# A change to a kernel

A Trainium2 kernel in raw Bass. Each change is traced through the code before it is run; then its result is given, and at the end why.

## The inputs

From the reference program:

~~~python
D_MODEL = 2048
BATCH = 1
SEQ = 256
DEPTH = 1
CHUNK = 64
PLE_DIM = 256
DN_HEADS = 16
DN_HEAD_DIM = 128
DN_WIDTH = DN_HEADS * DN_HEAD_DIM
SHORT_CONV = 4
CONV_CH = D_MODEL
CONV_KERNEL = 31
N_BRANCHES = 2
EPS = 1e-6
IN_SIZES = (3 * DN_WIDTH,
            DN_WIDTH,
            DN_HEADS,
            DN_HEADS,
            2 * CONV_CH,
            CONV_CH,
            N_BRANCHES * D_MODEL)
IN_COLS = sum(IN_SIZES)
DEPTH_2 = 2
N_MEM = 256
N_A_LAYERS = DEPTH_2 // 2
N_B_LAYERS = DEPTH_2 - N_A_LAYERS
HEAD_DIM = 128
MIX_WIDTH = D_MODEL
MEM_HEADS = 4
MEM_WIDTH = MEM_HEADS * HEAD_DIM
BRANCH_WIDTH = MIX_WIDTH - MEM_WIDTH
POOL_WINDOWS = (2, 4, 8, 16)
N_POOL_GROUPS = len(POOL_WINDOWS)
POOL_GROUP = BRANCH_WIDTH // N_POOL_GROUPS
MOBA_HEADS = BRANCH_WIDTH // HEAD_DIM
MOBA_BLOCK = 256
MOBA_TOPK = 3
Q_CHUNK = 64
IN_WIDTH = 2 * BRANCH_WIDTH + 2 * MEM_WIDTH
DEEPNORM_ALPHA = (2 * DEPTH_2) ** 0.25
DEEPNORM_BETA = (8 * DEPTH_2) ** -0.25
LN_EPS = 1e-5
def setup_inputs(seed=0):
    out = dict(first_inputs(seed))
    for name, value in second_inputs(seed + 1).items():
        if name != "x":
            out[name + "_2"] = value
    return out
def setup_inputs(seed=0):
    import zlib
    import numpy as np
    out = dict(_drawn_inputs(seed))
    spreads = {}
    factors = {'b_gate': 8.0,
     'b_dw': 3.751,
     'ln_g': 2.9,
     'ln_b': 8.0,
     'pool_scale_2': 23.804,
     'g_dn_out': 2.844,
     'mem_2': 3.883,
     'w_mem_kv_2': 3.765}
    for name, (base, spread) in spreads.items():
        noise = np.random.default_rng([zlib.crc32(name.encode()), seed]).standard_normal(out[name].shape)
        drawn = base * np.exp(spread * noise) if base else spread * noise
        out[name] = __import__('jax').numpy.asarray(drawn.astype(out[name].dtype))
    for name, factor in factors.items():
        out[name] = (out[name] * factor).astype(out[name].dtype)
    return out
~~~

## The kernel

This version passes the check below. Parts that the changes do not touch are left out, as marked.

~~~python
from contextlib import ExitStack
import numpy as np
import concourse.bass as bass
from concourse import mybir
F32 = mybir.dt.float32
F32R = mybir.dt.float32r
ALU = mybir.AluOpType
ACT = mybir.ActivationFunctionType
AX = mybir.AxisListType
P = 128
D = 2048
S = 256
TT = S // P
KC = D // P
NB = 512
# ... lines 16 to 18 left out
HEADS = 16
# ... lines 20 to 27 left out
COL_A, COL_BA, COL_B = 0, 4 * D, 4 * D + 2 * HEADS
COL_GATE_B = COL_B + 4 * D
# ... lines 30 to 41 left out
BLK_IN1 = BLK_KV + 6
BLK_OUT1 = BLK_IN1 + 8
BLK_END = BLK_OUT1 + 4
IN_ORDER = (0, 1, 2, 6, 3, 4, 5, 7)
CH_GPRE, CH_LNG, CH_LNB, CH_BDW = 0, 16, 32, 48
# ... lines 47 to 53 stand in the diff
GROUP = 4
EX_VB, EX_KEND, EX_ZS, EX_KQ, EX_END = 0, S, S + P, 2 * S + P, 3 * S + P
def shape_constants():
    i = np.arange(P)
    level5 = -1.0 * ((i[:, None] // 64 == i[None, :] // 64) & (i[:, None] // 32 % 2 == 1) & (i[None, :] // 32 % 2 == 0))
    parts = [np.eye(P), i[:, None] <= i[None, :], np.ones((P, P)), level5]
    return np.ascontiguousarray(np.concatenate([np.asarray(x, np.float32) for x in parts], axis=1))
def pool_bands():
    s = np.arange(S)
    out = np.zeros((S, len(POOL_WINDOWS), S), np.float32)
    for g, w in enumerate(POOL_WINDOWS):
# ... lines 65 to 72 left out
def program(nc, t, out, ctx):
    w_in = t["w_in"][0].rearrange("(k p) n -> p k n", p=P)
# ... lines 75 to 79 left out
    tokens = lambda a: a.rearrange("(t p) n -> p t n", p=P)
    gc_rows = nc.dram_tensor("gc_rows", (TT * HEADS, P), F32, kind="Internal").ap()
    gate_a_dram = nc.dram_tensor("gate_a_tanh", (S, D), F32, kind="Internal").ap()
    gate_b_dram = nc.dram_tensor("gate_b_tanh", (S, D), F32, kind="Internal").ap()
# ... lines 84 to 88 left out
    spot = [17 * kib]
    def sb(name, shape, dt=F32):
        h = nc.alloc_sbuf_tensor_at(name, shape, dt, offset=spot[0])
        spot[0] += (4 * int(np.prod(shape[1:])) + 31) // 32 * 32
        assert spot[0] <= nc.sbuf_usable_end
        return h
    def region(size):
        at = spot[0]
# ... lines 97 to 101 left out
    in_hi = sb("in_hi", [P, KC, S], F32R)
    in_lo = sb("in_lo", [P, KC, S], F32R)
# ... lines 104 to 106 left out
    at_b = spot[0]
    ub_hi = sb("ub_hi", [P, KC, S], F32R)
    ub_lo = sb("ub_lo", [P, KC, S], F32R)
    const = sb("const", [P, K_END])
    chan = sb("chan", [P, CH_END])
    head_all = sb("head_all", [P, HEADS, 12])
    half_g = sb("half_g", [P, P])
    small = sb("small", [P, 64])
    x_rms = small[:, 4:4 + TT]
    eps_col = sb("eps_col", [P, 1])
    halfpow = sb("halfpow", [P, 8])
    pool_eps = sb("pool_eps", [P, 12])
    at_g = spot[0]
# ... lines 120 to 127 stand in the diff
    sgl = sb("sgl", [P, 16, 32])
    dt_b = sb("dt_b", [P, HEADS])
    alog_b = sb("alog_b", [P, HEADS])
    gcT = sb("gcT", [TT * HEADS, P])
    baT = sb("baT", [2 * HEADS, S])
    spot[0] = at_b
# ... lines 134 to 139 left out
    spot[0] = at_g
# ... lines 141 to 153 left out
    assert spot[0] <= nc.sbuf_usable_end
    spot[0] = at_a
# ... lines 156 to 162 left out
    assert spot[0] <= at_a + 16 * kib
    spot[0] = at_a + 16 * kib
# ... lines 165 to 170 left out
    assert spot[0] <= at_a + 28 * kib
    spot[0] = at_a + 28 * kib
    kq4 = sb("kq4", [P, GROUP, 2, P])
    assert spot[0] <= at_b
    spot[0] = at_b
# ... lines 176 to 180 left out
    assert spot[0] <= at_b + 32 * kib
    spot[0] = at_g
# ... lines 183 to 185 left out
    spot[0] = at_b
    zb = sb("zb", [P, KC, S])
    ub = sb("ub", [P, KC, S])
    spot[0] = at_a
    mem_hi = sb("mem_hi", [P, KC, S], F32R)
    mem_lo = sb("mem_lo", [P, KC, S], F32R)
    spot[0] = at_a
# ... lines 193 to 196 left out
    spot[0] = at_a
# ... lines 198 to 201 left out
    assert spot[0] <= at_b
    spot[0] = at_a
    ln_b0 = sb("ln_b0", [P, D])
    spot[0] = at_a
    ln_vec_a = sb("ln_vec_a", [P, 2, D])
    spot[0] = at_b
    mo = sb("mo", [P, TT, D])
    xr = sb("xr", [P, TT, D])
    spot[0] = at_g
    mixf = sb("mixf", [P, TT, D])
    spot[0] = at_g
# ... lines 213 to 215 left out
    vec = sb("vec", [P, D])
    spot[0] = at_v
    gat_a = sb("gat_a", [P, 2, TT, NB])
    spot[0] = at_v
    mem_tok = sb("mem_tok", [P, 2, TT, NB])
    spot[0] = at_v
    bands = sb("bands", [P, TT, len(POOL_WINDOWS), S])
    at_s = spot[0]
    spot[0] = at_v
    pool_w_odd = sb("pool_w_odd", [P, 3, PG])
    spot[0] = at_v
    qT1 = sb("qT1", [P, MOBA_HEADS, S])
    mask = sb("mask", [P, 3 * P])
    spot[0] = at_s
# ... lines 230 to 232 left out
    spot[0] = at_s
    gat_b = sb("gat_b", [P, 2, TT, NB])
    spot[0] = at_s
# ... lines 236 to 243 left out
    assert spot[0] <= nc.sbuf_usable_end
    spot[0] = at_s
# ... lines 246 to 251 left out
    spot[0] = at_s + 4096
# ... lines 253 to 257 left out
    assert spot[0] <= nc.sbuf_usable_end
    pool_w = [pool_w_even, pool_w_odd]
    pairs = [nc.alloc_psum_tensor(f"pair{i}", [P, TT, NB], F32) for i in range(2)]
    QA, QB, RA, RB = (nc.alloc_psum_tensor(n, [P, NB], F32) for n in ("QA", "QB", "RA", "RB"))
    ident, triu = const[:, K_ID:K_ID + P], const[:, K_TRI:K_TRI + P]
    ones = const[:, K_ONE:K_ONE + P]
    level5 = const[:, K_LVL5:K_LVL5 + P]
    def both(x):
        return x.unsqueeze(1).broadcast_to([P, TT, P])
    sem = nc.alloc_semaphore
    w_loaded = [sem(f"w_loaded{u}") for u in range(UNITS)]
    hi_ready = [sem(f"hi_ready{u}") for u in range(UNITS)]
# ... lines 270 to 276 stand in the diff
             "z_tanh", "z_gated", "qkv_cols", "conv_filled", "cw_staged", "head_staged", "conv_tanh", "silu_done",
             "qkv_tokens", "tok_ready", "norms_summed", "pool_a", "scal_ready", "tok_scaled", "kq_cols", "kq_ready",
             "decay_diff", "decay_exp", "decay_ready", "kk_done", "ap_ready",
             "ap_stored", "sv_loaded", "sv_copied", "sv_step", "t_stored", "t_loaded", "tt_zeroed", "ap_loaded", "vbk_loaded", "zs_loaded",
             "rule_on_pe", "rule_on_act", "rule_on_dve", "pool_b", "og_ready", "og_cols", "oa_hi_done", "oa_lo_done",
# ... lines 282 to 297 left out
    def reach(eng, which, value):
        if not isinstance(value, int) or value > 0:
            eng.wait_ge(which, value)
    def load_unit(sp, blk, u, src):
        reach(sp, lo_ready[u], UK * blk)
        sp.dma_start(raw[:, u], src).then_inc(w_loaded[u], 16)
    def load_heads(sp, blk, base, h):
        for u in range(UNITS):
            reach(sp, lo_ready[u], UK * blk)
            for g in range(4):
                sp.dma_start(raw[:, u, :, g * P:(g + 1) * P],
                             w_in[:, u * UK:(u + 1) * UK, bass.ds(base + g * D + h * P, P)]).then_inc(w_loaded[u], 16)
# ... lines 310 to 336 left out
    def pe_block(pe, blk, parity, hi, lo, between=None):
        for q in range(KC):
            u = q // UK
            if q == 0:
                reach(pe, psum_free, blk - 1)
            pe.wait_ge(lo_ready[u], UK * blk + q % UK + 1)
            for tile in range(TT):
                o = pairs[parity][:, tile]
                xh, xl = hi[:, q, tile * P:(tile + 1) * P], lo[:, q, tile * P:(tile + 1) * P]
                wh, wl = w_hi[:, u % 2, q % UK], w_lo[:, u % 2, q % UK]
                pe.matmul(o, xh, wh, start=(q == 0), stop=False)
                pe.matmul(o, xh, wl, start=False, stop=False)
                mm = pe.matmul(o, xl, wh, start=False, stop=(q == KC - 1))
                if tile == TT - 1 and q == KC - 1:
                    mm.then_inc(psum_ready, 1)
                elif tile == TT - 1:
                    mm.then_inc(chunk_used, 1)
                if between:
                    between(2 * q + tile)
# ... lines 356 to 363 left out
    EVENLY = tuple(range(1, 2 * KC, 2))
    def dve_block(dve, blk, between=None, pieces_after=EVENLY):
        for hs in range(2 * KC):
            if between:
                between(hs)
            if hs in pieces_after:
                b, p = ahead(blk, pieces_after.index(hs), 1)
                if not isinstance(b, int) or b < BLK_END:
                    lo_piece(dve, b, p)
    def keys_pe(pe, h, hs):
        if hs == 3:
            pe.wait_ge(psum_free, BLK_A + h + 1)
            reach(pe, s["tok_ready"], h)
            for c in range(3):
                bank = QB[:, 0:S] if c == 2 else QA[:, c * S:(c + 1) * S]
                for tile in range(TT):
                    mm = pe.transpose(bank[:, tile * P:(tile + 1) * P], proj[:, tile, c * P:(c + 1) * P], ident)
            mm.then_inc(s["qkv_cols"], 1)
        if hs == 19:
            pe.wait_ge(s["silu_done"], h + 1)
            for tile in range(TT):
                for c in range(3):
                    mm = pe.transpose((QA, QB)[tile][:, c * P:(c + 1) * P], conv[:, c, tile * P:(tile + 1) * P], ident)
            mm.then_inc(s["qkv_tokens"], 1)
    def keys_act(act, h, par, hs):
        if hs == 0:
# ... lines 390 to 392 left out
            act.activation(proj[:, 0], pairs[par][:, 0], ACT.Copy, scale=x_rms[:, 0:1])
            act.activation(proj[:, 1], pairs[par][:, 1], ACT.Copy, scale=x_rms[:, 1:2]).then_inc(psum_free, 1)
        if hs == 1:
            act.wait_ge(psum_free, BLK_A + h + 1)
            act.activation(z_th[:, :, :], proj[:, :, 3 * P:4 * P], ACT.Tanh, scale=0.5).then_inc(s["z_tanh"], 1)
        if hs == 5:
# ... lines 399 to 401 left out
            for c in range(3):
                ins = act.activation(conv[:, c], conv_in[:, c, 0:S], ACT.Copy, scale=cw[:, 0, c:c + 1])
            ins.then_inc(tap_done, 1)
        if hs == 14:
            act.wait_ge(tap_done, SHORT * h + SHORT)
            act.activation(conv_th[:, :, :], conv[:, :, :], ACT.Tanh, scale=0.5).then_inc(s["conv_tanh"], 1)
        if hs == 20:
            act.wait_ge(s["qkv_tokens"], h + 1)
            reach(act, s["tok_scaled"], h)
            act.activation(tok[:, 0].rearrange("p c n -> p (c n)"), QA[:, 0:3 * P], ACT.Copy)
# ... lines 412 to 421 left out
    def keys_pool(pool, h, par):
# ... lines 423 to 427 left out
        taps = chan[:, CH_SHORT:CH_LONG].rearrange("p (k c h) -> p k c h", k=SHORT, c=3)
# ... lines 429 to 442 left out
    def keys_dve(dve, h, par, hs):
# ... lines 444 to 447 left out
        if hs == 4:
            dve.wait_ge(s["qkv_cols"], h + 1)
            dve.tensor_copy(conv_in[:, 0:2, SHORT - 1:SHORT - 1 + S], QA[:, :].rearrange("p (c n) -> p c n", c=2))
            dve.tensor_copy(conv_in[:, 2, SHORT - 1:SHORT - 1 + S], QB[:, 0:S]).then_inc(s["conv_filled"], 1)
        if hs in (7, 10, 13):
# ... lines 453 to 457 left out
        if hs == 12:
            dve.wait_ge(s["z_gated"], h + 1)
            reach(dve, s["ap_stored"], 32 * (h - 1))
            dve.tensor_tensor(ex[:, par, EX_ZS:EX_ZS + S].rearrange("p (t n) -> p t n", t=TT), z2[:, :, :], both(half_g[:, :]),
# ... lines 462 to 466 left out
    def scores_pe(pe, h, par, hs):
        if hs == 6:
            pe.wait_ge(s["tok_scaled"], h + 1)
            reach(pe, s["ap_ready"], h)
            for tile in range(TT):
                for c in range(3):
                    mm = pe.transpose((RA, RB)[tile][:, c * P:(c + 1) * P], scaled[:, tile, c], ident)
# ... lines 474 to 530 left out
    def all_heads_stored(eng):
        eng.wait_ge(s["ap_stored"], 32 * HEADS)
# ... lines 533 to 547 left out
    def solve_dve(dve, n):
        j, last = divmod(n, 2)
        rows, after = j + 1, SUB - 1 - j
        part = RB[:, S:S + rows * after].rearrange("p (r i) -> p r i", r=rows)
# ... lines 552 to 574 left out
    def t_in_sp(sp, g, k):
# ... lines 576 to 578 left out
        for b in range(P // SUB):
            rows = slice(SUB * b, SUB * (b + 1))
# ... lines 581 to 591 left out
    def zs_in(eng, g):
        eng.dma_start(zs4[:, :, :, :].rearrange("p h t n -> p h (t n)"), head_rows(ex_dram, g, EX_ZS, EX_KQ)).then_inc(s["zs_loaded"], 16)
# ... lines 594 to 605 left out
    def rule_pe(pe, g, hs):
# ... lines 607 to 622 left out
        for tile, at in ((0, 7), (1, 17)):
# ... lines 624 to 645 left out
        if hs == 13:
# ... lines 647 to 653 left out
            for h in range(GROUP):
                mm = pe.matmul(four_of(QA)[:, h], qk_of(h, 0), vn[:, h], start=True, stop=True)
# ... lines 656 to 669 left out
    def oa_pe(pe, g, hs):
        if hs == 1:
# ... lines 672 to 674 left out
            for c in range(2):
                for m in range(2):
                    for tile in range(TT):
                        mm = pe.transpose((QA, QB)[c][:, m * S + tile * P:m * S + (tile + 1) * P], o_t[:, tile, 2 * c + m], ident)
                mm.then_inc(s["og_cols"], 1)
    def rule_act(act, g, hs):
        for tile, at in ((0, 8), (1, 18)):
# ... lines 682 to 685 left out
            if hs == at + 2:
                act.wait_ge(*step(f"z_done{tile}", g))
                reach(act, *step(*(("v_done0", g) if tile else ("v_done1", g - 1))))
                act.activation(zneg[64:P].rearrange("p h n -> p (h n)"), RB[64:P, :], ACT.Copy, scale=-1.0).then_inc(s["rule_on_act"], 1)
# ... lines 690 to 693 left out
        if hs == 16:
            act.wait_ge(*step("qs1_done", g))
            reach(act, *step("o_ready1", g - 1))
            for h in range(GROUP):
                ins = act.activation(oq[:, h], four_of(RB)[:, h], ACT.Copy, scale=head_all[:, GROUP * g + h, 7:8])
# ... lines 699 to 703 left out
    def oa_act(act, g, hs):
        if hs == 2:
            if g == 1:
                act.wait_ge(s["ubz_stored"], 16 * KC)
            for c in range(2):
                act.wait_ge(s["og_cols"], 2 * g + c + 1)
                at = GROUP * g + 2 * c
                act.activation(oa_hi[:, at:at + 2].rearrange("p k n -> p (k n)"), (QA, QB)[c][:, :], ACT.Copy).then_inc(s["oa_hi_done"], 1)
# ... lines 712 to 723 left out
    def rule_dve(dve, g, hs):
# ... lines 725 to 734 left out
        for tile, at in ((0, 12), (1, 22)):
# ... lines 736 to 742 left out
        if hs == 14:
            dve.wait_ge(*step("o_done0", g))
            reach(dve, s["og_cols"], 2 * g)
            dve.tensor_copy(o_t[:, 0], four_of(QA)).then_inc(s["rule_on_dve"], 1)
# ... lines 747 to 769 left out
    def oa_dve(dve, g, hs):
        if hs == 3:
            if g == 1:
                dve.wait_ge(s["gate_a_stored"], 16 * KC)
            for c in range(2):
                dve.wait_ge(s["oa_hi_done"], 2 * g + c + 1)
                at = GROUP * g + 2 * c
                dve.tensor_tensor(oa_lo[:, at:at + 2].rearrange("p k n -> p (k n)"), (QA, QB)[c][:, :],
# ... lines 778 to 782 left out
    def group_sp(sp, j):
        reach(sp, s["gate_biased"], j)
        sp.dma_start(bg[:, :], t["b_gate"][0:1, bass.ds(j * P, P)].rearrange("a n -> (a n)").partition_broadcast(P))\
          .then_inc(s["bg_loaded"], 16)
    def group_out_sp(sp, j):
        sp.wait_ge(s["b_tanh"], j + 1)
        sp.dma_start(tokens(gate_a_dram)[:, :, bass.ds(j * P, P)], bth[:, :, 2]).then_inc(s["gate_a_stored"], 16)
    def group_pe(pe, j, par, hs):
        if hs == 5:
            pe.wait_ge(s["glu_ready"], j + 1)
            reach(pe, s["b_cols_taken"], j)
            for n, src in enumerate((glu2, z2b)):
                for tile in range(TT):
                    mm = pe.transpose(QA[:, n * S + tile * P:n * S + (tile + 1) * P], src[:, tile], ident)
            mm.then_inc(s["b_cols"], 1)
    def group_act(act, j, par, hs):
        if hs == 0:
            act.wait_ge(psum_ready, BLK_B + j + 1)
            reach(act, s["glu_ready"], j)
            act.activation(bproj[:, 0], pairs[par][:, 0], ACT.Copy, scale=x_rms[:, 0:1])
            act.activation(bproj[:, 1], pairs[par][:, 1], ACT.Copy, scale=x_rms[:, 1:2]).then_inc(psum_free, 1)
        if hs == 1:
            act.wait_ge(s["gate_biased"], j + 1)
            reach(act, s["gate_a_stored"], 16 * j)
            act.activation(bth[:, :, :, :].rearrange("p t c n -> p t (c n)"), bproj[:, :, P:NB], ACT.Tanh, scale=0.5)\
               .then_inc(s["b_tanh"], 1)
        if hs == 5:
            act.wait_ge(s["b_cols"], j + 1)
            reach(act, s["u_ready"], j - 1)
            act.activation(upad[:, par, LONG - 1:LONG - 1 + S], QA[:, 0:S], ACT.Copy, scale=0.5)
            reach(act, s["ubz_stored"], 16 * (j - 1))
            act.activation(ubz[:, par, 0], QA[:, S:2 * S], ACT.Copy, scale=0.25)\
               .then_inc(s["b_cols_taken"], 1)
        if 8 <= hs < 8 + 2 * POOL_TAPS and hs % 2 == 0:
# ... lines 817 to 822 left out
            act.activation(tap[:, n % 2], upad[:, par, k:k + S], ACT.Copy, scale=cwl[:, k:k + 1])\
               .then_inc(tap_ready[n % 2], 1)
    def group_pool(pool, j, par):
        reach(pool, s["u_summed"], j)
        reach(pool, s["pool_taps"], (POOL_TAPS - 1) * j)
        taps = chan[:, CH_LONG:CH_END].rearrange("p (k g) -> p k g", g=KC)
        pool.tensor_copy(cwl[:, LONG:LONG + 1], chan[:, bass.ds(CH_BDW + j, 1)])
# ... lines 830 to 839 left out
    def group_dve(dve, j, par, hs):
# ... lines 841 to 851 left out
        if 6 <= hs < 6 + DVE_TAPS:
            k = hs - 6
            src, a = upad[:, par, k:k + S], taps_sum[:, (k % 2) * S:(k % 2 + 1) * S]
            if k == 0:
# ... lines 856 to 861 left out
                dve.tensor_scalar(a, src, cwl[:, 0:1], cwl[:, LONG:LONG + 1], ALU.mult, ALU.add).then_inc(long_tap[0], 1)
            elif k == 1:
                dve.tensor_scalar(a, src, cwl[:, 1:2], None, ALU.mult).then_inc(long_tap[1], 1)
            else:
                n = (DVE_TAPS + 1 - k % 2) // 2
                dve.wait_ge(long_tap[k % 2], n * j + k // 2)
                dve.scalar_tensor_tensor(a, src, cwl[:, k:k + 1], a, ALU.mult, ALU.add).then_inc(long_tap[k % 2], 1)
# ... lines 869 to 898 left out
    BANKS = (QA, QB, RA, RB)
    def turn_pe(pe, base, src, first_wait, groups=range(KC // 2)):
        for g in groups:
            first_wait(g)
            reach(pe, s["turned_lo"], base + g - 3)
            for k in (2 * g, 2 * g + 1):
                for tile in range(TT):
                    mm = pe.transpose(BANKS[(base + g) % 4][:, (k % 2) * S + tile * P:(k % 2) * S + (tile + 1) * P],
                                      src(tile, k), ident)
            mm.then_inc(s["turned"], 1)
    def turn_act(act, base, hi, scale=None, factor=1.0, groups=range(KC // 2)):
        for g in groups:
            act.wait_ge(s["turned"], base + g + 1)
            if scale is None:
                ins = act.activation(hi[:, 2 * g:2 * g + 2].rearrange("p k n -> p (k n)"), BANKS[(base + g) % 4][:, :], ACT.Copy, scale=factor)
            else:
                for k in range(2):
                    ins = act.activation(hi[:, 2 * g + k], BANKS[(base + g) % 4][:, k * S:(k + 1) * S], ACT.Copy,
                                         scale=scale[:, 2 * g + k:2 * g + k + 1])
            ins.then_inc(s["turned_hi"], 1)
    def turn_dve(dve, base, hi, lo, scale=None, factor=1.0, groups=range(KC // 2)):
        for g in groups:
            dve.wait_ge(s["turned_hi"], base + g + 1)
            if scale is None:
                ins = dve.scalar_tensor_tensor(lo[:, 2 * g:2 * g + 2].rearrange("p k n -> p (k n)"), BANKS[(base + g) % 4][:, :], factor,
                                               hi[:, 2 * g:2 * g + 2].rearrange("p k n -> p (k n)").bitcast(F32),
                                               ALU.mult, ALU.subtract)
            else:
                for k in range(2):
                    ins = dve.scalar_tensor_tensor(lo[:, 2 * g + k], BANKS[(base + g) % 4][:, k * S:(k + 1) * S],
                                                   scale[:, 2 * g + k:2 * g + k + 1], hi[:, 2 * g + k].bitcast(F32),
# ... lines 930 to 949 stand in the diff
        sp.wait_ge(s["gc_stored"], 16)
        sp.wait_ge(s["head_ready"], 1)
# ... lines 952 to 966 stand in the diff
        for k in range(KC):
            pe.matmul(RA[0:2 * HEADS, 0:S], ba_hi[:, k], in_hi[:, k], start=(k == 0), stop=False)
            pe.matmul(RA[0:2 * HEADS, 0:S], ba_lo[:, k], in_hi[:, k], start=False, stop=False)
            mm = pe.matmul(RA[0:2 * HEADS, 0:S], ba_hi[:, k], in_lo[:, k], start=False, stop=(k == KC - 1))
        mm.then_inc(s["ba_done"], 1)
    def decays_turn_pe(pe):
        pe.wait_ge(s["baT_copied"], 1)
        for tile in range(TT):
            mm = pe.transpose(RB[:, tile * 2 * HEADS:(tile + 1) * 2 * HEADS], baT[:, tile * P:(tile + 1) * P],
                              ident[0:2 * HEADS, 0:2 * HEADS])
        mm.then_inc(s["ba_done"], 1)
    def decays_pe(pe):
        pe.wait_ge(s["sg_g"], 1)
        pe.matmul(QA[:, 0:2 * HEADS], triu, sgl[:, 15], start=True, stop=True)
        pe.matmul(QB[:, 0:2 * HEADS], ones, sgl[:, 15], start=True, stop=True).then_inc(s["gc_done"], 1)
# ... lines 982 to 990 stand in the diff
        act.activation(ba_hi[:, :, :], ba_raw[:, :, :], ACT.Copy).then_inc(s["ba_split"], 1)
        for tile in range(TT):
            reach(act, s["x_ss"], tile)
            act.activation(x_squares[:, :], x_tok[:, tile], ACT.Square, accum_out=small[:, tile:tile + 1])\
               .then_inc(s["x_ss"], 1)
    def decays_act(act):
        v = lambda i: sgl[:, i]
        act.wait_ge(s["ba_out"], 1)
        act.activation(v(2), v(1), ACT.Exp, scale=-1.0).then_inc(s["sg_a"], 1)
        act.wait_ge(s["ba_in"], 80)
        act.activation(v(14)[:, 0:HEADS], alog_b[:, :], ACT.Exp).then_inc(s["sg_a"], 1)
        act.activation(v(13), v(7), ACT.Tanh, scale=0.5).then_inc(s["sg_a"], 1)
        act.wait_ge(s["sg_exp"], 1)
        act.activation(v(5), v(3), ACT.Ln).then_inc(s["sg_a"], 1)
        act.wait_ge(s["gc_copied"], 2)
# ... lines 1006 to 1009 left out
    def start_pool(pool):
# ... lines 1011 to 1014 left out
        pool.memset(conv_in[:, :, 0:SHORT - 1], 0.0).then_inc(s["pads_ready"], 1)
        pool.wait_ge(s["pads_ready"], 1)
        pool.wait_ge(s["x_ss"], TT)
        pool.tensor_scalar(small[:, 2:4], small[:, 0:2], 1.0 / D, EPS, ALU.mult, ALU.add).then_inc(s["x_rms"], 1)
# ... lines 1019 to 1028 stand in the diff
           .then_inc(s["ba_lo_ready"], 1)
    def decays_dve(dve):
        n = [0]
        def then(ins):
            n[0] += 1
# ... lines 1034 to 1040 left out
        dve.wait_ge(s["ba_in"], 80)
        dve.wait_ge(s["x_rms"], 2)
        for tile in range(TT):
            bank = RB[:, tile * 2 * HEADS:(tile + 1) * 2 * HEADS]
            dve.tensor_scalar(w(7)[:, tile], bank[:, 0:HEADS], x_rms[:, tile:tile + 1], None, ALU.mult)
            ins = dve.scalar_tensor_tensor(w(0)[:, tile], bank[:, HEADS:2 * HEADS], x_rms[:, tile:tile + 1], dt_b[:, :],
                                           ALU.mult, ALU.add)
        then(ins)
        dve.tensor_scalar(v(12), v(0), 0.0, None, ALU.max)
        dve.scalar_tensor_tensor(v(1), v(0), -1.0, v(0), ALU.mult, ALU.max).then_inc(s["ba_out"], 1)
        then(dve.tensor_scalar(half_g[:, :], half_g[:, :], 0.5 * float(P) ** 0.5, None, ALU.mult))
# ... lines 1052 to 1054 left out
        then(dve.tensor_scalar(v(4), v(3), -1.0, None, ALU.add))
        then(dve.tensor_scalar(v(6), v(4), 0.0, None, ALU.is_equal))
        then(dve.tensor_tensor(v(8), v(4), v(6), ALU.add))
        then(dve.reciprocal(v(9), v(8)))
        then(dve.tensor_tensor(v(10), v(9), v(2), ALU.mult))
        dve.wait_ge(s["sg_a"], 4)
        then(dve.tensor_tensor(v(11), v(10), v(5), ALU.mult))
        then(dve.tensor_tensor(v(8), v(6), v(2), ALU.mult))
        then(dve.tensor_tensor(v(11), v(11), v(8), ALU.add))
        then(dve.tensor_tensor(v(11), v(11), v(12), ALU.add))
# ... lines 1065 to 1070 left out
        dve.tensor_copy(v(0), QA[:, 0:2 * HEADS]).then_inc(s["gc_copied"], 1)
        dve.wait_ge(s["gc_copied"], 1)
        dve.tensor_copy(hv[:, 2], w(0))
        dve.tensor_tensor(v(1), QB[:, 0:2 * HEADS], v(0), ALU.subtract).then_inc(s["gc_copied"], 1)
        dve.wait_ge(s["gcT_done"], 1)
        dve.tensor_copy(gcT[:, :], QA[0:TT * HEADS, 0:P]).then_inc(s["gc_copied"], 1)
        dve.wait_ge(s["sg_a"], 6)
        dve.tensor_scalar(hv[:, 4], hv[:, 3], -1.0, None, ALU.mult).then_inc(s["head_ready"], 1)
    def ready(eng, blk):
        eng.wait_ge(psum_ready, blk + 1)
        eng.wait_ge(psum_free, blk)
# ... lines 1082 to 1084 left out
    cols = lambda n: slice(n * NB, (n + 1) * NB)
# ... lines 1086 to 1090 left out
    MEM_TURNS = {BLK_Y + 6: (0, 12), BLK_Y + 7: (4, 14)}
    X_TURNS = {BLK_MEM_V0: (0, TURN_X1), BLK_MEM1: (1, TURN_X2)}
    LN0 = 32 * (BLK_Y + 2 - BLK_GB)
    def norm_b_pe(pe, at):
        at -= LN0
        if 2 <= at < 6:
# ... lines 1097 to 1099 left out
            for j in range(4 * c, 4 * c + 4):
                mm = pe.matmul(QA[:, 0:S], ones, ub[:, j], start=(j == 0), stop=(j == KC - 1))
# ... lines 1102 to 1109 left out
    def norm_b_act(act, at):
        at -= LN0
        if at == 6:
            act.wait_ge(s["var_done"], 1)
            act.activation(mub[:, :], QA[:, 0:S], ACT.Copy, scale=1.0 / D).then_inc(s["mean_ready"], 1)
# ... lines 1115 to 1119 left out
        if at == 18:
            act.wait_ge(s["var_done"], 5)
            act.activation(rsb[:, :], QB[:, 0:S], ACT.Sqrt, scale=1.0 / D, bias=eps_col[:, :]).then_inc(s["mean_ready"], 1)
        if at >= 22 and (at - 22) % 8 == 0 and at < 22 + 32:
            c = (at - 22) // 8
            act.wait_ge(s["ln_scaled"], c + 1)
            for j in range(4 * c, 4 * c + 4):
                ins = act.activation(ub[:, j], ub[:, j], ACT.Identity, scale=chan[:, CH_LNG + j:CH_LNG + j + 1],
                                     bias=chan[:, CH_LNB + j:CH_LNB + j + 1])
            ins.then_inc(s["ln_affine"], 1)
        if at >= 24 and (at - 24) % 8 == 0 and at < 24 + 32:
# ... lines 1131 to 1133 left out
            act.activation(sqb[:, c % 2], ub[:, 4 * c:4 * c + 4], ACT.Tanh, scale=0.5).then_inc(s["ln_tanh"], 1)
# ... lines 1135 to 1178 left out
    def attention(at, step):
        for blk, first, n in ATT_AT.values():
            p, hs = divmod(at - 32 * (blk - BLK_GB), PERIOD)
            for second in (True, False):
                if at >= 32 * (blk - BLK_GB) and 0 <= p - second < n:
                    step(first + p - second, hs, second)
# ... lines 1185 to 1188 left out
    def attend_pe(pe, i, hs, second):
        q, k, v, causal, to = ATTEND[i]
        if second and hs == 1:
            pe.wait_ge(s["probs_ready"], i + 1)
            reach(pe, s["probT_ready"], i)
            for tile in range(TT):
                at, keys = score_span(causal, tile)
                for c in range(at, at + keys, P):
                    mm = pe.transpose(RB[:, c:c + P], sc[:, c:c + P], ident)
            mm.then_inc(s["probs_turned"], 1)
        if second and hs == 4:
            pe.wait_ge(s["probT_ready"], i + 1)
            reach(pe, s["att_ready"], i)
            for tile in range(TT):
                at, keys = score_span(causal, tile)
                n = keys // P
                for key in range(n):
                    mm = pe.matmul(QA[:, tile * P:(tile + 1) * P], probT[:, at + key * P:at + (key + 1) * P], v(key),
# ... lines 1207 to 1223 left out
    def attend_act(act, i, hs, second):
        to = ATTEND[i][4]
        mx, sums, inv = st[:, 48:50], st[:, 50:52], st[:, 52:54]
        if second and hs == 4:
            act.wait_ge(s["attended"], i + 1)
            act.wait_ge(s["sums_inverted"], i + 1)
            for tile in range(TT):
                ins = act.activation(mo[:, tile, to:to + P], QA[:, tile * P:(tile + 1) * P], ACT.Copy, scale=inv[:, tile:tile + 1])
# ... lines 1232 to 1275 left out
    def heads_pe(pe, n, stage, hs, blk):
        if hs in (2, 4):
# ... lines 1278 to 1282 left out
            for m in range(2):
                for tile in range(TT):
                    c = (2 * r + m) * P
                    mm = pe.transpose(QB[:, m * S + tile * P:m * S + (tile + 1) * P], stage[:, tile, c:c + P], ident)
# ... lines 1287 to 1296 left out
        if hs in (2, 4):
# ... lines 1298 to 1302 left out
    RMS = {BLK_OUT: (0, 1.0 / D, EPS, 1.0), BLK_PLE: (1, 0.25 / D, EPS, 0.5)}
# ... lines 1304 to 1397 left out
    def pool_pe(pe, blk, hs):
        if blk == POOL_BLK and hs >= 4 and hs % 4 == 0 and hs < 28:
# ... lines 1400 to 1404 left out
            for m in range(2):
                c = 2 * r + m
                for tile in range(TT):
                    first = tile * P
# ... lines 1409 to 1436 left out
    OWN = {BLK_OUT0: (TURN_M0, mo, "mixed_ready", 0, 0.5), BLK_KV: (TURN_H1, xr, "ln_done", 0, 1.0),
           BLK_OUT1: (TURN_M1, mo, "mixed_ready", 4, 0.5)}
    OWN_AT = {0: 1, 3: 2, 7: 3, 11: 4, 15: 5, 19: 6, 23: 7}
    def own_pe(pe, blk, g):
        base, src, what, per, _ = OWN[blk]
        turn_pe(pe, base, whole(src), lambda g: pe.wait_ge(s[what], per + g // 2 + 1), range(g, g + 1))
# ... lines 1443 to 1445 left out
        turn_dve(dve, OWN[blk][0], in_hi, in_lo, factor=OWN[blk][4], groups=range(g, g + 1))
    def beside_pe(pe, blk, hs):
        at = 32 * (blk - BLK_GB) + hs
# ... lines 1449 to 1457 left out
        if blk in Y_TURNS and hs == 4:
            n, base = Y_TURNS[blk]
            turn_pe(pe, base, whole(mixf), lambda g: pe.wait_ge(s["mix_ready"], n + 1), range(2 * n, 2 * n + 2))
        if blk in MEM_TURNS and hs in MEM_AT:
            first, base = MEM_TURNS[blk]
# ... lines 1463 to 1468 left out
        if blk in X_TURNS and hs >= 12 and hs % 2 == 0 and hs < 28:
            g = (hs - 12) // 2
            n, base = X_TURNS[blk]
            turn_pe(pe, base, whole(xr), lambda g: pe.wait_ge(s["x_added"], 4 * n + g // 2 + 1), range(g, g + 1))
# ... lines 1473 to 1520 left out
    def beside_act(act, blk, hs):
        at = 32 * (blk - BLK_GB) + hs
# ... lines 1523 to 1536 left out
        if BLK_GB <= done < BLK_GB + 4 and hs in (4, 9):
            n = done - BLK_GB
            if hs == 4:
                act.wait_ge(psum_free, done + 1)
                act.activation(gst[:, n % 2], gst[:, n % 2], ACT.Tanh, scale=0.5).then_inc(s["gb_tanh"], 1)
            else:
                act.wait_ge(s["gb_tanh"], n + 1)
                reach(act, s["gb_stored"], 16 * n)
                act.dma_start(tokens(gate_b_dram)[:, :, cols(n)], gst[:, n % 2]).then_inc(s["gb_stored"], 16)
# ... lines 1546 to 1551 left out
        if blk in MEM_TURNS and hs in MEM_AT:
            first, base = MEM_TURNS[blk]
# ... lines 1554 to 1583 left out
        if blk == BLK_PLE and hs == 2:
            act.wait_ge(s["e_done"], 1)
            act.activation(pT[:, :, :].rearrange("p k n -> p (k n)"), QA[:, :], ACT.Copy).then_inc(s["pT_ready"], 1)
# ... lines 1587 to 1599 left out
    def ple_act(act, done, hs):
        n = done - BLK_PLE
        if hs == 0:
# ... lines 1603 to 1605 left out
            for tile in range(TT):
                ins = act.activation(stage0[:, tile], pairs[done % 2][:, tile], ACT.Tanh, scale=0.5)
# ... lines 1608 to 1621 left out
    def beside_dve(dve, blk, hs):
        at = 32 * (blk - BLK_GB) + hs
# ... lines 1624 to 1626 left out
        if BLK_GB <= done < BLK_GB + 4 and hs == 0:
# ... lines 1628 to 1632 left out
            for tile in range(TT):
                ins = dve.scalar_tensor_tensor(gst[:, n % 2, tile], pairs[done % 2][:, tile], x_rms[:, tile:tile + 1],
# ... lines 1635 to 1661 left out
        if blk in Y_TURNS and hs == 4:
            n, base = Y_TURNS[blk]
            turn_dve(dve, base, in_hi, in_lo, factor=0.5, groups=range(2 * n, 2 * n + 2))
        if blk in MEM_TURNS and hs in MEM_AT:
            first, base = MEM_TURNS[blk]
            g = first + MEM_AT.index(hs)
            turn_dve(dve, base, mem_hi, mem_lo, groups=range(g, g + 1))
# ... lines 1669 to 1677 left out
        if blk in X_TURNS and hs >= 12 and hs % 2 == 0 and hs < 28:
            g = (hs - 12) // 2
            turn_dve(dve, X_TURNS[blk][1], in_hi, in_lo, groups=range(g, g + 1))
# ... lines 1681 to 1719 left out
    def tail_dve(dve):
        for blk in range(BLK_GB, BLK_END):
            before_dve(dve, blk)
            dve_block(dve, blk, lambda hs: beside_dve(dve, blk, hs))
# ... lines 1724 to 1730 left out
    def tail_pool(pool):
        def load(to, src, done):
            pool.dma_start(to, src).then_inc(s[done], 16)
# ... lines 1734 to 1736 left out
        row_of = lambda a: a.partition_broadcast(P)
        mem = lambda c: load(mem_tok[:, c % 2], tokens(t["mem_2"][0])[:, :, cols(c)], f"mem_loaded{c % 2}")
        gate_a = lambda n: load(gat_a[:, n % 2], tokens(gate_a_dram)[:, :, cols(n)], f"gat_loaded{n % 2}")
        gate_b = lambda n: load(gat_b[:, n % 2], tokens(gate_b_dram)[:, :, cols(n)], f"gat_loaded{n % 2}")
        def reload(to, i, c):
            half = slice(c * KC // 2, (c + 1) * KC // 2)
            pool.dma_start(to[:, half], ubz_dram[half, :, i].rearrange("k p n -> p k n")).then_inc(s["ubz_loaded"], 16)
        load(vec[:, :], row_of(t["b_gate"][0, D:2 * D]), "vec_loaded")
# ... lines 1745 to 1747 left out
        after(gate_a_stored=16 * KC)
# ... lines 1749 to 1758 left out
        after(ubz_loaded=32)
        for c in range(2):
            reload(zb, 0, c)
        after(ub_hi_done=4, ln_gated=4)
        after(gb_stored=64)
# ... lines 1764 to 1775 left out
        load(xr[:, :, :], tokens(t["x"][0]), "vec_loaded")
        after(turned=TURN_MEM + 8)
        load(vec[:, :], row_of(t["g_post"][0]), "vec_loaded")
        rms_pool(pool, 0)
        after(mo_scaled=4)
        load(vec[:, :], row_of(t["g_ple"][0]), "vec_loaded")
        load(p_tok[:, :, :], tokens(t["p"][0, 0]), "vec_loaded")
# ... lines 1783 to 1786 left out
        after(mo_scaled=8)
# ... lines 1788 to 1795 left out
        after(pool_done=POOLED + 4)
# ... lines 1797 to 1799 left out
        after(pool_done=POOLED + 4, ln_gain=4)
        load(mask[:, :], t["causal_mask"], "vec_loaded")
        after(mixed_ready=8, attended=len(ATTEND))
# ... lines 1803 to 1805 left out
    SOURCES = [(w_in, COL_GATE_B + n * NB) for n in range(4)]
# ... lines 1807 to 1812 left out
    assert len(SOURCES) == BLK_END - BLK_GB
    def tail_sp(sp):
        for blk, (w, col) in enumerate(SOURCES, BLK_GB):
# ... lines 1816 to 1832 left out
        for c in range(4):
            sp.wait_ge(s["ln_done"], 4 + c + 1)
            sp.dma_start(tokens(out)[:, :, cols(c)], xr[:, :, cols(c)]).then_inc(s["out_stored"], 16)
# ... lines 1836 to 1838 left out
    def _(sp):
# ... lines 1840 to 1859 left out
            if j == 14:
                solve_out_sp(sp)
            if j == 15:
                t_in_sp(sp, 0, 1)
                t_in_sp(sp, 0, 0)
# ... lines 1865 to 1872 stand in the diff
                turn(eng)
            if hs == (14 if turn else 5):
                then(eng)
        return between
    def beside(parts):
# ... lines 1878 to 1880 left out
        return between
    @block.tensor
    def _(pe):
        keys = lambda h, par, hs: keys_pe(pe, h, hs)
# ... lines 1885 to 1892 stand in the diff
        heads(2, 1)
        with pe.Fori(4, HEADS, 2) as h:
            for i in range(2):
                heads(h, i)
        pe_block(pe, BLK_B, 0, in_hi, in_lo, beside([(scores, HEADS - 2, 0), (keys, HEADS - 1, 1)]))
        pe_block(pe, BLK_B + 1, 1, in_hi, in_lo, beside([(scores, HEADS - 1, 1), (group, 0, 0)]))
        groups = lambda j, i: pe_block(pe, BLK_B + j + i, i, in_hi, in_lo, beside([(group, j + (i - 1), 1 - i)]))
# ... lines 1900 to 1906 left out
    def _(act):
# ... lines 1908 to 1913 left out
        act_block(act, 0, decays_beside(decays_first_act, decays_act, act))
        act.wait_ge(s["x_rms"], 2)
# ... lines 1916 to 1935 left out
    def _(dve):
        keys = lambda h, par, hs: keys_dve(dve, h, par, hs)
        scores = lambda h, par, hs: scores_dve(dve, h, par, hs)
        group = lambda j, par, hs: group_dve(dve, j, par, hs)
# ... lines 1940 to 1946 stand in the diff
        heads = lambda h, i: dve_block(dve, h + i, beside([(scores, h + (i - 2), i), (keys, h + (i - 1), 1 - i)]))
        heads(2, 0)
        heads(2, 1)
        with dve.Fori(4, HEADS, 2) as h:
            for i in range(2):
                heads(h, i)
        dve_block(dve, BLK_B, beside([(scores, HEADS - 2, 0), (keys, HEADS - 1, 1)]))
        dve_block(dve, BLK_B + 1, beside([(scores, HEADS - 1, 1), (group, 0, 0)]))
# ... lines 1955 to 1957 left out
                if 0 <= n < SOLVE_STEPS:
                    solve_dve(dve, n)
        for j in range(2, KC):
            dve_block(dve, BLK_B + j, beside([(group, j - 1, 1 - j % 2), (solve, BLK_B + j, 0)]))
# ... lines 1962 to 1969 stand in the diff
        with pool.Fori(3, HEADS - 1, 2) as h:
            for i in range(2):
                keys_pool(pool, h + i, 1 - i)
        keys_pool(pool, HEADS - 1, 1)
# ... lines 1974 to 1981 left out
def kernel(**inputs):
# ... lines 1983 to 1985 left out
    inputs = dict(inputs, shape_constants=shape_constants(), pool_bands=pool_bands(), causal_mask=causal_mask())
# ... lines 1987 to 1990 left out
    out = nc.dram_tensor("out_0_dram", (1, S, D), F32, kind="ExternalOutput").ap()
# ... lines 1992 to 1994 left out
~~~

## The check

Each version is built for the chip and then run in the instruction-level simulator with its race detector on. The run must end, and the outputs must be finite and agree with the reference within bounds. A version can fail by a data race, a semaphore race, a deadlock, NaN or inf, wrong values, a read of memory that it has not written, or a refusal by the build. The simulator fills memory that was never written with NaN and refuses most reads of bytes that still belong to an earlier tile.

## Change 1, to the kernel above

~~~diff
--- before.py
+++ after.py
@@ -47,7 +47,7 @@
 CH_SHORT = 64
 CH_LONG = CH_SHORT + SHORT * 3 * HEADS
 CH_END = CH_LONG + LONG * KC
-ROW_TILES = [(CH_GPRE, 64), (CH_SHORT, 96), (CH_SHORT + 96, 96)] + [(CH_LONG + 124 * i, 124) for i in range(4)]
+ROW_TILES = [(CH_GPRE, 16), (CH_LNG, 48), (CH_SHORT, 96), (CH_SHORT + 96, 96)] + [(CH_LONG + 124 * i, 124) for i in range(4)]
 K_ID, K_TRI, K_ONE, K_LVL5 = 0, P, 2 * P, 3 * P
 K_END = 4 * P
 SUB = 32
@@ -120,8 +120,9 @@
     spot[0] = at_a
     x_tok = sb("x_tok", [P, TT, D])
     x_squares = sb("x_squares", [P, D])
+    rows = sb("rows", [P, len(ROW_TILES), P])
+    assert spot[0] <= at_b
     spot[0] = at_b
-    rows = sb("rows", [P, len(ROW_TILES), P])
     ba_raw = sb("ba_raw", [P, KC, 2 * HEADS])
     ba_hi = sb("ba_hi", [P, KC, 2 * HEADS], F32R)
     ba_lo = sb("ba_lo", [P, KC, 2 * HEADS], F32R)
@@ -270,7 +271,7 @@
     lo_ready = [sem(f"lo_ready{u}") for u in range(UNITS)]
     chunk_used = sem("chunk_used")
     psum_ready, psum_free = sem("psum_ready"), sem("psum_free")
-    names = ("rows_in", "x_in", "ba_in", "rows_cols", "chan_ready", "x_ss", "x_rms",
+    names = ("rows_in", "gain_in", "x_in0", "x_in1", "ba_in", "rows_cols", "chan_ready", "x_ss", "x_rms",
              "ba_split", "ba_lo_ready", "ba_done", "baT_copied", "ba_out", "sg_v", "sg_a", "sg_exp", "sg_g", "gc_done", "gc_copied",
              "gcT_done", "gc_stored", "head_ready", "turned", "turned_hi", "turned_lo",
              "pads_ready", "tap_done",
@@ -930,20 +931,23 @@
                                                    ALU.mult, ALU.subtract)
             ins.then_inc(s["turned_lo"], 1)
     def start_sp(sp):
-        sp.dma_start(const[:, K_ID:K_ID + P], t["shape_constants"][:, K_ID:K_ID + P]).then_inc(s["rows_in"], 16)
-        vecs = [t[n].rearrange("a (r c) -> (a r) c", c=P) for n in ("g_pre", "ln_g", "ln_b", "b_dw")]
+        sp.dma_start(const[:, K_ID:K_ID + P], t["shape_constants"][:, K_ID:K_ID + P]).then_inc(s["gain_in"], 16)
+        sp.dma_start(rows[0:KC, 0], t["g_pre"].rearrange("a (r c) -> (a r) c", c=P)).then_inc(s["gain_in"], 16)
+    def small_loads_act(act):
+        act.dma_start(half_g[:, :], t["g_dn_out"][0].partition_broadcast(P)).then_inc(s["ba_in"], 16)
+        act.dma_start(ba_raw[:, :, :], w_in[:, :, COL_BA:COL_BA + 2 * HEADS]).then_inc(s["ba_in"], 16)
+        act.dma_start(const[:, P:], t["shape_constants"][:, P:]).then_inc(s["ba_in"], 16)
+        act.dma_start(dt_b[:, :], t["dt_bias"][0].partition_broadcast(P)).then_inc(s["ba_in"], 16)
+        act.dma_start(alog_b[:, :], t["a_log"][0].partition_broadcast(P)).then_inc(s["ba_in"], 16)
+    def rows_loads_pool(pool):
+        vecs = [t[n].rearrange("a (r c) -> (a r) c", c=P) for n in ("ln_g", "ln_b", "b_dw")]
         for i, v in enumerate(vecs):
-            sp.dma_start(rows[16 * i:16 * (i + 1), 0], v).then_inc(s["rows_in"], 16)
+            pool.dma_start(rows[16 * i:16 * (i + 1), 1], v).then_inc(s["rows_in"], 16)
         short = t["w_conv_qkv"][0].rearrange("k (r c) -> (k r) c", c=P)
         long = t["w_dw"][0].rearrange("k (r c) -> (k r) c", c=P)
-        for i, (at, n) in enumerate(ROW_TILES[1:], 1):
+        for i, (at, n) in enumerate(ROW_TILES[2:], 2):
             src = short[at - CH_SHORT:at - CH_SHORT + n] if at < CH_LONG else long[at - CH_LONG:at - CH_LONG + n]
-            sp.dma_start(rows[0:n, i], src).then_inc(s["rows_in"], 16)
-        sp.dma_start(ba_raw[:, :, :], w_in[:, :, COL_BA:COL_BA + 2 * HEADS]).then_inc(s["ba_in"], 16)
-        sp.dma_start(const[:, P:], t["shape_constants"][:, P:]).then_inc(s["ba_in"], 16)
-        sp.dma_start(dt_b[:, :], t["dt_bias"][0].partition_broadcast(P)).then_inc(s["ba_in"], 16)
-        sp.dma_start(alog_b[:, :], t["a_log"][0].partition_broadcast(P)).then_inc(s["ba_in"], 16)
-        sp.dma_start(half_g[:, :], t["g_dn_out"][0].partition_broadcast(P)).then_inc(s["ba_in"], 16)
+            pool.dma_start(rows[0:n, i], src).then_inc(s["rows_in"], 16)
     def decays_sp(sp):
         sp.wait_ge(s["gc_copied"], 3)
         sp.dma_start(gc_rows, gcT[:, :]).then_inc(s["gc_stored"], 16)
@@ -952,15 +956,23 @@
         sp.wait_ge(s["ba_done"], 2)
         sp.dma_start(gc_b[:, :, :], gc_rows.partition_broadcast(P)).then_inc(s["gc_stored"], 16)
     def start_pe(pe):
-        pe.wait_ge(s["rows_in"], 16 * (4 + len(ROW_TILES)))
-        for i, (at, n) in enumerate(ROW_TILES):
+        pe.wait_ge(s["gain_in"], 32)
+        pe.transpose(QA[:, 0:KC], rows[0:KC, 0], ident[0:KC, 0:KC]).then_inc(s["rows_cols"], 1)
+        def first(g):
+            if g == 0:
+                pe.wait_ge(s["chan_ready"], 1)
+            if g % 4 == 0:
+                pe.wait_ge(s[f"x_in{g // 4}"], 16)
+        turn_pe(pe, 0, lambda tile, k: x_tok[:, tile, k * P:(k + 1) * P], first)
+    def rows_pe(pe, hs):
+        i = hs - ROWS_AT
+        if 0 < i < len(ROW_TILES):
+            at, n = ROW_TILES[i]
+            if i == 1:
+                pe.wait_ge(s["rows_in"], 16 * (len(ROW_TILES) + 1))
+                pe.wait_ge(s["gc_copied"], 3)
             reach(pe, s["chan_ready"], i - 1)
             pe.transpose((QA, QB)[i % 2][:, 0:n], rows[0:n, i], ident[0:n, 0:n]).then_inc(s["rows_cols"], 1)
-        def first(g):
-            if g == 0:
-                pe.wait_ge(s["x_in"], 32)
-                pe.wait_ge(s["chan_ready"], len(ROW_TILES))
-        turn_pe(pe, 0, lambda tile, k: x_tok[:, tile, k * P:(k + 1) * P], first)
     def decays_first_pe(pe):
         pe.wait_ge(s["turned_lo"], KC // 2)
         pe.wait_ge(s["ba_lo_ready"], 1)
@@ -982,9 +994,11 @@
         pe.wait_ge(s["gc_copied"], 1)
         pe.transpose(QA[0:TT * HEADS, 0:P], sgl[:, 0], ident).then_inc(s["gcT_done"], 1)
     def start_act(act):
-        for tile in range(TT):
-            act.dma_start(x_tok[:, tile], tokens(t["x"][0])[:, tile]).then_inc(s["x_in"], 16)
-        act.wait_ge(s["chan_ready"], len(ROW_TILES))
+        for c in range(2):
+            half = slice(c * D // 2, (c + 1) * D // 2)
+            act.dma_start(x_tok[:, :, half], tokens(t["x"][0])[:, :, half]).then_inc(s[f"x_in{c}"], 16)
+        small_loads_act(act)
+        act.wait_ge(s["chan_ready"], 1)
         turn_act(act, 0, in_hi, scale=chan[:, CH_GPRE:CH_GPRE + KC])
     def decays_first_act(act):
         act.wait_ge(s["ba_in"], 80)
@@ -1019,10 +1033,16 @@
         pool.wait_ge(s["x_rms"], 1)
         pool.tensor_tensor(small[:, 4:6], small[:, 2:4], halfpow[:, 0:2], ALU.pow).then_inc(s["x_rms"], 1)
     def start_dve(dve):
-        for i, (at, n) in enumerate(ROW_TILES):
+        dve.wait_ge(s["rows_cols"], 1)
+        dve.tensor_copy(chan[:, 0:KC], QA[:, 0:KC]).then_inc(s["chan_ready"], 1)
+        turn_dve(dve, 0, in_hi, in_lo, scale=chan[:, CH_GPRE:CH_GPRE + KC])
+    ROWS_AT = 19
+    def rows_dve(dve, hs):
+        i = hs - ROWS_AT
+        if 0 < i < len(ROW_TILES):
+            at, n = ROW_TILES[i]
             dve.wait_ge(s["rows_cols"], i + 1)
             dve.tensor_copy(chan[:, at:at + n], (QA, QB)[i % 2][:, 0:n]).then_inc(s["chan_ready"], 1)
-        turn_dve(dve, 0, in_hi, in_lo, scale=chan[:, CH_GPRE:CH_GPRE + KC])
     def decays_first_dve(dve):
         dve.wait_ge(s["ba_split"], 1)
         dve.tensor_tensor(ba_lo[:, :, :], ba_raw[:, :, :], ba_hi[:, :, :].bitcast(F32), ALU.subtract)\
@@ -1865,8 +1885,10 @@
         group_out_sp(sp, KC - 2)
         group_sp(sp, KC - 1)
         tail_sp(sp)
-    def decays_beside(first, then, eng, turn=None):
+    def decays_beside(first, then, eng, turn=None, rows=None):
         def between(hs):
+            if rows:
+                rows(eng, hs)
             if hs == 2:
                 first(eng)
             if hs == 6 and turn:
@@ -1885,8 +1907,9 @@
         scores = lambda h, par, hs: scores_pe(pe, h, par, hs)
         group = lambda j, par, hs: group_pe(pe, j, par, hs)
         start_pe(pe)
-        pe_block(pe, 0, 0, in_hi, in_lo, decays_beside(decays_first_pe, decays_pe, pe, decays_turn_pe))
+        pe_block(pe, 0, 0, in_hi, in_lo, decays_beside(decays_first_pe, decays_pe, pe, decays_turn_pe, rows_pe))
         pe.wait_ge(s["head_ready"], 1)
+        pe.wait_ge(s["chan_ready"], len(ROW_TILES))
         pe_block(pe, 1, 1, in_hi, in_lo, beside([(keys, 0, 0)]))
         heads = lambda h, i: pe_block(pe, h + i, i, in_hi, in_lo, beside([(scores, h + (i - 2), i), (keys, h + (i - 1), 1 - i)]))
         heads(2, 0)
@@ -1940,7 +1963,7 @@
         start_dve(dve)
         for q in range(AHEAD):
             lo_piece(dve, 0, q)
-        dve_block(dve, 0, decays_beside(decays_first_dve, decays_dve, dve))
+        dve_block(dve, 0, decays_beside(decays_first_dve, decays_dve, dve, rows=rows_dve))
         dve.wait_ge(s["gc_stored"], 32)
         dve.wait_ge(s["pads_ready"], 3)
         dve_block(dve, 1, beside([(keys, 0, 0)]))
@@ -1962,8 +1985,10 @@
         tail_dve(dve)
     @block.gpsimd
     def _(pool):
+        rows_loads_pool(pool)
         start_pool(pool)
         pool.wait_ge(s["head_ready"], 1)
+        pool.wait_ge(s["chan_ready"], len(ROW_TILES))
         b_buffers_pool(pool)
         for h in range(3):
             keys_pool(pool, h, h % 2)
~~~

### Trace

1. Hunks in order.
 - `ROW_TILES` goes from 7 to 8 entries: (0,16), (16,48), (64,96), (160,96), then 256, 380, 504, 628 with 124 each.
 - `rows` moves from `at_b` to `at_a` behind `x_tok` and `x_squares`; `ba_raw`, `ba_hi`, `ba_lo` and the temporaries after them slide down.
 - Semaphore `x_in` becomes `x_in0` and `x_in1`; `gain_in` is new.
 - `start_sp` keeps two loads. Five small loads go to the scalar queue and nine row loads to the gpsimd queue.
 - `start_pe` turns only tile 0 of `rows`. `rows_pe` turns tiles 1 to 7 through QB and QA inside block 0.
 - `start_act` loads x by column halves and waits for `chan_ready` 1.
 - `start_dve` copies 16 columns; `rows_dve` copies the rest. `ROWS_AT` is 19.
 - `decays_beside` gains `rows`. PE and pool gain waits for `chan_ready` 8.

2. Indices. Tile 1 holds `ln_g` in rows 0–15, `ln_b` in 16–31 and `b_dw` in 32–47. Its columns land at 16 + row, so `b_dw` starts at 48 = `CH_BDW`, and `ln_b` at 32 = `CH_LNB`. Tile 2 takes `short[0:96]`, tile 3 `short[96:192]`, and tile 4 `long[0:124]`. The last tile ends at 628 + 124 = 752 = 256 + 31·16, which is `CH_END`. Each transpose reads only `rows[0:n, i]`, all of it loaded. This closes.

3. Space. From `at_a`, `x_tok` is 16384 bytes, `x_squares` 8192 and `rows` 8·128·4 = 4096, 28672 in all. `kq4` starts at `at_a + 28*kib`, is 4096 bytes long, and passes `assert spot[0] <= at_b`. The new assert holds, and the `at_b` temporaries shrink.

4. Load counts. `gain_in` gets 2·16 = 32, and PE waits for 32. `rows_in` gets 3 vectors and 6 tiles, 9·16 = 144; the wait is 16·(8 + 1) = 144. `ba_in` still gets five increments of 16, 80. Each x half has its own semaphore with one DMA. The Trainium skill's DMA page says that a partial count tells nothing about which bytes landed and that full counts are safe; every wait here is for a full total.

5. x by halves. In `turn_pe`, g = 0 waits `x_in0`, and g = 0..3 read columns 0–1023 of both tiles. g = 4 waits `x_in1` and reads from 1024. `act` later squares the whole of `x_tok[:, tile]`. Is it ordered after both loads? It has first waited for `turned` 8, which PE raises after both waits. Closed.

6. Start banks and gain. PE writes QA[:, 0:16], DVE waits `rows_cols` 1, copies and raises `chan_ready` to 1. PE waits for that before turning group 0 into QA. DVE then uses its own fresh `chan[:, 0:16]` as a pointer scalar. The Trainium skill's VectorE page warns that program order alone does not make this safe. `turn_dve` waits for `turned_hi` 1, which ACT raises after waiting `chan_ready` 1, so the copy is complete. Closed.

7. Row turns by hand, i = hs − 19.
 - hs 20: i = 1, QB. PE waits `rows_in` 144 and `gc_copied` 3, and raises `rows_cols` to 2. DVE waits for 2 and raises `chan_ready` to 2.
 - hs 21: i = 2, QA. The wait is `chan_ready` 1. QA was last read by the `gcT` copy, which is `gc_copied` 3.
 - hs 22: i = 3, QB, waits 2, which is the copy of i = 1.
 - hs 26: i = 7, QB, waits 6, which is the copy of i = 5. The end is `rows_cols` 8 and `chan_ready` 8.
 The counts agree at every trip, and both banks are guarded against DVE.

8. Could ACT still be reading QB at hs 20? After `gc_copied` 2, `decays_act` has left-out lines, and an exponential of the chunk total straight from QB is possible there. `gc_copied` 3 would not order that read. Another path must be tested. DVE runs `decays_dve` at hs 5 and there executes `dve.wait_ge(s["sg_a"], 6)`. Before it, DVE has produced `AHEAD` pieces and those of hs 1 and 3. PE reaches hs 20 only after `lo_ready` for q = 10, the eleventh piece. That piece comes after the `sg_a` wait if `AHEAD` is at most 8. The value is not printed. The low-part buffer has two slots of `UK` pieces, so an `AHEAD` above 2·`UK` is unlikely. `UK` is left out too; a value of 4 gives the likely bound 8. With that value, any ACT read counted by `sg_a` 6 precedes the row turns. This closes on a hidden constant and leaves some doubt.

9. Deadlock in block 0? PE's existing `decays_pe` at hs 14 needs q = 7 while DVE stands at hs 5, so `AHEAD` is at least 6 in the working code. At hs 20 PE needs pieces to q = 10; DVE has made `AHEAD` + 10 before its own hs 20. At hs 26 PE needs 14 pieces and DVE has `AHEAD` + 13. PE's wait at trip i is for a DVE copy two trips earlier. From PE, DVE's piece at an odd hs needs only buffers freed `2*UK` pieces before. No cycle appears. The gpsimd row loads stand ahead of every wait on that queue, so `rows_in` always completes.

10. Does anything overwrite `rows` before hs 26? `gc_b` is written after `head_ready`, which DVE raises at hs 5, well before the turns. Its address is left out. Its DMA waits for `gc_stored` 16, `head_ready` and `ba_done` 2, exactly the last reads of `gcT`, `sgl` and the `ba` buffers. That points to an overlap with `at_b`, which `rows` has left. ACT writes `proj` only after `psum_ready` 1, raised by the q = 15 matmul, and TensorE matmuls complete in program order per the Trainium skill, so the transposes are finished. `b_buffers_pool` and `keys_pool` follow the new pool wait for `chan_ready` 8. The early `conv_in` memset has a left-out address. It already ran beside `x_tok` and `x_squares`, which rules those 24 KiB out, but the print does not exclude the next 4.

11. Later readers. Pool reads `chan` taps after `chan_ready` 8. PE enters block 1, where keys use QA and QB, after 8. DVE waits for `pads_ready` 3; it has already passed hs 26 by itself, so pool's longer wait cannot block it. `const[:, P:]` is read by PE after `sg_g`, which follows DVE's `ba_in` 80. `half_g`, `dt_b` and `alog_b` are read after `ba_in` 80. `ROWS_AT` is bound before the blocks call `rows_pe`. The name `rows` inside `decays_beside` is a parameter and hides the buffer only there. The plain copies without a cast are legal on the scalar and gpsimd queues.

12. Weighing. No certain fault was found. The riskiest new accesses are the reuse of QB at hs 20, held by `gc_copied` 3 and by the `lo_ready` chain behind `sg_a` 6, and the later reading of `rows` in its new place, held by `psum_ready`, by pool's `chan_ready` wait and by the probable place of `gc_b`. What remains is a possible race at a hidden address. The forecast is a pass.

Verdict before the run: it passes the check (chance of passing: 85 in 100).

### Result

The version passed the check. It also gave the right result on a Trainium2 chip.

## Why change 1 passed

A near version failed with a data race:

~~~text
PsumBankConflict: PSUM bank conflict (core 0): PE WRITE(QA) and the earlier DVE READ(QA) both use PSUM bank 4, partitions 0-31, and nothing orders them: the earlier instruction is DVE instruction #68 and engine PE is only synchronized with DVE instructions through #67.
Prior Instruction I-14882 : DVE TensorCopy wait:S[rows_cols]>=7 out=[dt.float32@chan_59_set+504:[[752, 128], [1, 124]]] in=[dt.float32@QA_set:[[512, 128], [1, 124]]]  update:S[chan_ready]++1
[cut]
~~~

From that version to this one:

~~~diff
--- before.py
+++ after.py
@@ -1910,4 +1910,5 @@
         pe_block(pe, 0, 0, in_hi, in_lo, decays_beside(decays_first_pe, decays_pe, pe, decays_turn_pe, rows_pe))
         pe.wait_ge(s["head_ready"], 1)
+        pe.wait_ge(s["chan_ready"], len(ROW_TILES))
         pe_block(pe, 1, 1, in_hi, in_lo, beside([(keys, 0, 0)]))
         heads = lambda h, i: pe_block(pe, h + i, i, in_hi, in_lo, beside([(scores, h + (i - 2), i), (keys, h + (i - 1), 1 - i)]))
~~~

The tight place is the hand-over of QA and QB after the last row turns. Inside `rows_pe`, `reach(pe, s["chan_ready"], i - 1)` protects each turn against the copy two trips back. The last turn, i = 7, therefore waits for 6, the copy of i = 5. The copies of i = 6 (QA) and i = 7 (QB), which raise `chan_ready` to 7 and 8, have no later turn to wait for them.

The next PE write to QA is likely the `keys_pe` transpose at hs 3 of block 1. Its `psum_free` wait and zero-valued `tok_ready` wait do not follow those DVE copies.

The added `pe.wait_ge(s["chan_ready"], len(ROW_TILES))` waits for 8 and covers both copies. The near version lacks exactly this line. Its message names the DVE copy with `S[rows_cols]>=7` and 124 columns at chan offset +504, which is tile i = 6 (504 = 380 + 124), reading QA. "only synchronized with DVE instructions through #67" matches the copy of i = 5.

The message and the code settle the case. The Trainium skill's PSUM page adds that two engines in one bank and quadrant at once raise an error. The near version on a chip was not run.

The trace in hindsight. The forecast was right. The deciding step is 11, "PE enters block 1, where keys use QA and QB, after 8". It gives the closing line in one clause, without noting that the in-loop waits reach only 6. Step 12 ranks QB at hs 20 and the place of `rows` as riskiest, yet the near version broke at the exit of the row turns. No numerical statement recounted is false: 144, 28672, 752 and the bound 8 hold.

Step 8 rests on the unprinted `AHEAD` and `UK`. Step 10 rests on left-out addresses of `gc_b` and `conv_in` and on a left-out wait in `keys_act`. The simulator pass shows no conflict there in this build, and the chip gave the right result; neither supplies the hidden values.

To carry over. When alternating-bank work with a wait two trips back is moved in front of another user of the banks, check the loop's exit: the last two reads need a wait that covers them before the next writer.
